# A change to a kernel

A Trainium2 kernel in Tile. Each change is traced through the code before it is run; then its result is given, and at the end why.

## The inputs

From the reference program:

~~~python
D_MODEL = 2048
BATCH = 1
SEQ = 256
DEPTH = 2
N_A_LAYERS = DEPTH // 2
N_B_LAYERS = DEPTH - N_A_LAYERS
CHUNK = 128
A_EXPAND = 2
A_WIDTH = A_EXPAND * D_MODEL
A_GROUPS = 8
A_GROUP_DIM = A_WIDTH // A_GROUPS
B_HEADS = 16
B_HEAD_DIM = D_MODEL // B_HEADS
B_WIDTH = B_HEADS * B_HEAD_DIM
Q_BLOCK = 128
DN_ALPHA = (2.0 * DEPTH) ** 0.25
DN_BETA = (8.0 * DEPTH) ** -0.25
LN_EPS = 1e-5
kernel_name = "yoco_gmlp_stickbreaking_deepnorm"
_drawn_inputs = setup_inputs
def setup_inputs(seed: int = 0) -> dict:
    key = jax.random.key(seed)
    ks = jax.random.split(key, 16)
    f32 = jnp.float32
    x = jax.random.normal(ks[0], (BATCH, SEQ, D_MODEL), f32)
    a_w_in = jax.random.normal(ks[1], (N_A_LAYERS, D_MODEL, 3 * A_WIDTH), f32) * D_MODEL ** -0.5
    a_b_in = 0.02 * jax.random.normal(ks[2], (N_A_LAYERS, 3 * A_WIDTH), f32)
    a_vln_g = 1.0 + 0.02 * jax.random.normal(ks[3], (N_A_LAYERS, A_WIDTH), f32)
    a_vln_b = 0.02 * jax.random.normal(ks[4], (N_A_LAYERS, A_WIDTH), f32)
    a_w_s = jax.random.normal(ks[5], (N_A_LAYERS, A_GROUPS, CHUNK, CHUNK), f32) * CHUNK ** -0.5
    a_b_s = 1.0 + 0.02 * jax.random.normal(ks[6], (N_A_LAYERS, A_GROUPS, CHUNK), f32)
    a_w_out = jax.random.normal(ks[7], (N_A_LAYERS, A_WIDTH, D_MODEL), f32) * (A_WIDTH ** -0.5 * DN_BETA)
    kv_w = jax.random.normal(ks[8], (D_MODEL, 2 * B_WIDTH), f32) * D_MODEL ** -0.5
    b_w_in = jax.random.normal(ks[9], (N_B_LAYERS, D_MODEL, 2 * B_WIDTH), f32) * D_MODEL ** -0.5
    b_w_out = jax.random.normal(ks[10], (N_B_LAYERS, B_WIDTH, D_MODEL), f32) * (B_WIDTH ** -0.5 * DN_BETA)
    ln_g = 1.0 + 0.02 * jax.random.normal(ks[11], (DEPTH, D_MODEL), f32)
    ln_b = 0.02 * jax.random.normal(ks[12], (DEPTH, D_MODEL), f32)
    return {"x": x, "a_w_in": a_w_in, "a_b_in": a_b_in, "a_vln_g": a_vln_g, "a_vln_b": a_vln_b,
            "a_w_s": a_w_s, "a_b_s": a_b_s, "a_w_out": a_w_out, "kv_w": kv_w,
            "b_w_in": b_w_in, "b_w_out": b_w_out, "ln_g": ln_g, "ln_b": ln_b}
def setup_inputs(seed=0):
    import zlib
    import numpy as np
    out = dict(_drawn_inputs(seed))
    spreads = {}
    factors = {'a_b_in': 8.0, 'a_vln_g': 8.0, 'a_vln_b': 8.0, 'a_b_s': 8.0}
    for name, (base, spread) in spreads.items():
        noise = np.random.default_rng([zlib.crc32(name.encode()), seed]).standard_normal(out[name].shape)
        drawn = base * np.exp(spread * noise) if base else spread * noise
        out[name] = __import__('jax').numpy.asarray(drawn.astype(out[name].dtype))
    for name, factor in factors.items():
        out[name] = (out[name] * factor).astype(out[name].dtype)
    return out
~~~

## The kernel

This version passes the check below.

~~~python
from contextlib import ExitStack
import concourse.bass as bass
import concourse.tile as tile
from concourse import mybir
from concourse.masks import make_identity
from concourse._compat import with_exitstack
F32 = mybir.dt.float32
F32R = mybir.dt.float32r
AF = mybir.ActivationFunctionType
ALU = mybir.AluOpType
PSUM = bass.MemoryType.PSUM
P = 128
D = 2048
S = 256
NTOK = S // P
AW = 4096
G = 8
NT = 512
KD = D // P
KA = AW // P
HEADS = 16
HPT = NT // P
ALPHA = 4.0 ** 0.25
EPS = 1e-5
SCALE = float(P) ** -0.5
CK = 2
WB = 5
TAIL = 7
WARM = 8
@with_exitstack
def trunk_kernel(ctx, tc, x, xT, w_in, b_in, vln_g, vln_b, w_sT, b_sT, w_out, kv_w, bw_in, bw_out, ln_g, ln_b, out):
    nc = tc.nc
    const = ctx.enter_context(tc.tile_pool(name="const", bufs=1))
    wraw = ctx.enter_context(tc.tile_pool(name="wraw", bufs=5))
    wspl = ctx.enter_context(tc.tile_pool(name="wspl", bufs=WB))
    big = ctx.enter_context(tc.tile_pool(name="big", bufs=20))
    bcp = ctx.enter_context(tc.tile_pool(name="bcp", bufs=3))
    small = ctx.enter_context(tc.tile_pool(name="small", bufs=4))
    ps_acc = ctx.enter_context(tc.tile_pool(name="ps_acc", bufs=4, space=PSUM))
    ps_aux = ctx.enter_context(tc.tile_pool(name="ps_aux", bufs=4, space=PSUM))
    uid = [0]
    def nm(s):
        uid[0] += 1
        return f"{s}_{uid[0]}"
    def big_tile(shape, dt, s):
        return big.tile(shape, dt, tag="big", name=nm(s))
    def aux(s):
        return ps_aux.tile([P, NT], F32, tag="aux", name=nm(s))
    def bcast(row, q=nc.gpsimd):
        t = bcp.tile([P, NT], F32, tag="bc", name=nm("bc"))
        q.dma_start(t, row.partition_broadcast(P))
        return t
    def split(hi, lo, src):
        nc.scalar.copy(hi, src)
        nc.vector.tensor_tensor(out=lo, in0=src, in1=hi.bitcast(F32), op=ALU.subtract)
    def mm3(acc, ah, al, bh, bl, start, stop, **kw):
        nc.tensor.matmul(acc, lhsT=ah, rhs=bh, start=start, stop=False, **kw)
        nc.tensor.matmul(acc, lhsT=ah, rhs=bl, start=False, stop=False, **kw)
        nc.tensor.matmul(acc, lhsT=al, rhs=bh, start=False, stop=stop, **kw)
    ident = const.tile([P, P], F32, name="ident")
    make_identity(nc, ident)
    zrow = big_tile([P, NT], F32, "zrow")
    nc.vector.memset(zrow, 0.0)
    eps_t = const.tile([P, 1], F32, name="eps_t")
    nc.vector.memset(eps_t, EPS)
    lut = small.tile([P, 1], F32, tag="lut", name="lut", bufs=1)
    nc.scalar.activation(lut, eps_t, AF.Gelu_apprx_tanh)
    wz = big_tile([P, NT], F32R, "wz")
    nc.vector.tensor_copy(wz, zrow)
    warm = aux("warm")
    for i in range(WARM):
        nc.tensor.matmul(warm, lhsT=wz[:, 0:P], rhs=wz, start=(i == 0), stop=(i == WARM - 1))
    xTh = const.tile([P, KD, S], F32R, name="xTh")
    xTl = const.tile([P, KD, S], F32R, name="xTl")
    def load_chunk(wv, c, col0, spill=False, ahead=None):
        r = wraw.tile([P, CK, NT], F32, tag="raw", name=nm("raw"))
        src = wv[:, c * CK : (c + 1) * CK, col0 : col0 + NT]
        if not ahead:
            nc.sync.dma_start(r, src)
        if spill:
            wh, wl = big_tile([P, CK, NT], F32R, "wh"), big_tile([P, CK, NT], F32R, "wl")
        else:
            wh = wspl.tile([P, CK, NT], F32R, tag="wh", name=nm("wh"))
            wl = wspl.tile([P, CK, NT], F32R, tag="wl", name=nm("wl"))
        if ahead:
            for j in range(CK):
                ahead(j - CK)
                nc.sync.dma_start(r[:, j, :], src[:, j, :])
                split(wh[:, j, :], wl[:, j, :], r[:, j, :])
        else:
            split(wh, wl, r)
        return wh, wl
    def gemm(w, col0, nk, stat, evac, tail=0, head=0, ahead=None, halves=False):
        accs = [ps_acc.tile([P, NT], F32, tag="acc", name=nm("acc")) for _ in range(NTOK)]
        wv = w.rearrange("(k p) n -> p k n", p=P)
        nch = nk // CK
        wh, wl = [None] * nch, [None] * nch
        def load(c):
            halve = halves and c == 0
            if ahead and not halve:
                ahead(c)
            wh[c], wl[c] = load_chunk(wv, c, col0, spill=nch - tail <= c < nch - WB, ahead=ahead if halve else None)
        def use(c, toks):
            for j in range(CK):
                k = c * CK + j
                sh, sl = stat(k)
                for tok in toks:
                    ts = slice(tok * P, (tok + 1) * P)
                    mm3(accs[tok], sh[:, ts], sl[:, ts], wh[c][:, j, :], wl[c][:, j, :],
                        start=(k == 0), stop=(k == nk - 1))
        both = list(range(NTOK))
        for c in range(head):
            load(c)
            use(c, [0])
        for c in range(head):
            use(c, [1])
        for c in range(head, nch - tail):
            load(c)
            use(c, both)
        for c in range(nch - tail, nch):
            load(c)
            use(c, [0])
        if tail:
            evac(0, accs[0])
            for c in range(nch - tail, nch):
                use(c, [1])
            evac(1, accs[1])
        else:
            for tok in both:
                evac(tok, accs[tok])
    def rsqrt_var(mv, s):
        ve = small.tile([P, 1], F32, tag="ve", name=nm("ve"))
        nc.vector.tensor_scalar(out=ve, in0=mv[:, 1:2], scalar1=EPS, scalar2=None, op0=ALU.add)
        sd = small.tile([P, 1], F32, tag="sd", name=nm("sd"))
        nc.scalar.activation(sd, ve, AF.Sqrt)
        y0 = small.tile([P, 1], F32, tag="y0", name=nm("y0"))
        nc.vector.reciprocal(y0, sd)
        t = small.tile([P, 1], F32, tag="nt", name=nm("nt"))
        nc.vector.tensor_scalar(out=t, in0=y0, scalar1=y0, scalar2=ve, op0=ALU.mult, op1=ALU.mult)
        t2 = small.tile([P, 1], F32, tag="nt2", name=nm("nt2"))
        nc.vector.tensor_scalar(out=t2, in0=t, scalar1=-0.5, scalar2=1.5, op0=ALU.mult, op1=ALU.add)
        y1 = small.tile([P, 1], F32, tag="y1", name=nm(s))
        nc.vector.tensor_tensor(out=y1, in0=y0, in1=t2, op=ALU.mult)
        return y1
    def aggregate(stats, s):
        mv = small.tile([P, 2], F32, tag="mv", name=nm("mv"))
        nc.vector.bn_aggr(mv, stats)
        return mv, rsqrt_var(mv, s)
    def ln_apply(dst, src, mv, rstd, g, b):
        nc.vector.scalar_tensor_tensor(out=dst, in0=src, scalar=mv[:, 0:1], in1=g, op0=ALU.subtract, op1=ALU.mult)
        nc.vector.scalar_tensor_tensor(out=dst, in0=dst, scalar=rstd, in1=b, op0=ALU.mult, op1=ALU.add)
    xTv = xT.rearrange("(k p) t -> p k t", p=P)
    def load_xT(a, b, q):
        xr = big_tile([P, b - a, S], F32, "xTr")
        q.dma_start(xr, xTv[:, a:b, :])
        for i in range(a, b, 2):
            e = min(i + 2, b)
            split(xTh[:, i:e, :], xTl[:, i:e, :], xr[:, i - a : e - a, :])
    def xstat(k):
        return xTh[:, k, :], xTl[:, k, :]
    def x_ahead(c):
        if c < 0:
            load_xT(c + CK, c + CK + 1, nc.scalar)
        else:
            load_xT(c * CK, (c + 1) * CK, nc.sync)
    vt = []
    vstats = const.tile([P, NTOK, G, 6], F32, name="vstats")
    for n in range(G):
        v = big_tile([P, NTOK, NT], F32, "v")
        vt.append(v)
        bias = []
        def ahead(c, n=n, bias=bias):
            if n == 0:
                x_ahead(c)
            if c == 5:
                bias.append(bcast(b_in[AW + n * NT : AW + (n + 1) * NT], nc.sync))
        def evac_v(tok, acc, v=v, bias=bias, n=n):
            nc.vector.tensor_tensor(out=v[:, tok, :], in0=acc, in1=bias[0], op=ALU.add)
            nc.scalar.activation(v[:, tok, :], v[:, tok, :], AF.Gelu_apprx_tanh)
            nc.vector.bn_stats(vstats[:, tok, n, :], v[:, tok, :])
        gemm(w_in, AW + n * NT, KD, xstat, evac_v, ahead=ahead, halves=n == 0)
    wsh = big_tile([P, G, P], F32R, "wsh")
    wsl = big_tile([P, G, P], F32R, "wsl")
    wsr = big_tile([P, G, P], F32, "wsr")
    nc.sync.dma_start(wsr, w_sT.rearrange("g s t -> s g t"))
    nc.gpsimd.affine_select(out=wsr, in_=wsr, pattern=[[0, G], [1, P]], base=0, channel_multiplier=-1,
                            compare_op=ALU.is_ge, fill=0.0)
    split(wsh, wsl, wsr)
    bs = const.tile([P, G], F32, name="bs")
    nc.sync.dma_start(bs, b_sT)
    vmv, vrs = [], []
    for tok in range(NTOK):
        m, r = aggregate(vstats[:, tok, :, :], f"vrs{tok}")
        m2 = const.tile([P, 2], F32, name=f"vmv{tok}")
        r2 = const.tile([P, 1], F32, name=f"vrstd{tok}")
        nc.vector.tensor_copy(m2, m)
        nc.vector.tensor_copy(r2, r)
        vmv.append(m2)
        vrs.append(r2)
    zTh, zTl = [], []
    for n in range(G):
        gam = bcast(vln_g[n * NT : (n + 1) * NT])
        bet = bcast(vln_b[n * NT : (n + 1) * NT])
        v = vt[n]
        vh = big_tile([P, NTOK, NT], F32R, "vh")
        vl = big_tile([P, NTOK, NT], F32R, "vl")
        for tok in range(NTOK):
            ln_apply(v[:, tok, :], v[:, tok, :], vmv[tok], vrs[tok], gam, bet)
            split(vh[:, tok, :], vl[:, tok, :], v[:, tok, :])
        u = big_tile([P, NTOK, NT], F32, "u")
        ubias = bcast(b_in[n * NT : (n + 1) * NT])
        def evac_u(tok, acc, u=u, bias=ubias, vh=vh, vl=vl, n=n):
            nc.vector.tensor_tensor(out=u[:, tok, :], in0=acc, in1=bias, op=ALU.add)
            nc.scalar.activation(u[:, tok, :], u[:, tok, :], AF.Gelu_apprx_tanh)
            mp = aux("mix")
            mm3(mp, wsh[:, n, :], wsl[:, n, :], vh[:, tok, :], vl[:, tok, :], True, True)
            nc.vector.scalar_tensor_tensor(out=u[:, tok, :], in0=mp, scalar=bs[:, n : n + 1], in1=u[:, tok, :],
                                           op0=ALU.add, op1=ALU.mult)
        gemm(w_in, n * NT, KD, xstat, evac_u)
        gt = big_tile([P, NTOK, NT], F32, "g")
        gbias = bcast(b_in[2 * AW + n * NT : 2 * AW + (n + 1) * NT])
        def evac_g(tok, acc, gt=gt, bias=gbias, u=u):
            nc.vector.tensor_tensor(out=gt[:, tok, :], in0=acc, in1=bias, op=ALU.add)
            nc.scalar.activation(gt[:, tok, :], gt[:, tok, :], AF.Silu)
            nc.vector.tensor_tensor(out=gt[:, tok, :], in0=gt[:, tok, :], in1=u[:, tok, :], op=ALU.mult)
        gemm(w_in, 2 * AW + n * NT, KD, xstat, evac_g)
        zh = big_tile([P, HPT, S], F32R, "zh")
        zl = big_tile([P, HPT, S], F32R, "zl")
        zTh.append(zh)
        zTl.append(zl)
        for half in range(2):
            tp = aux("ztp")
            for kk in range(2):
                for tok in range(NTOK):
                    c = (2 * half + kk) * P
                    nc.tensor.transpose(out=tp[:, (kk * NTOK + tok) * P : (kk * NTOK + tok + 1) * P],
                                        in_=gt[:, tok, c : c + P], identity=ident)
            hs = slice(2 * half, 2 * half + 2)
            split(zh[:, hs, :], zl[:, hs, :], tp.rearrange("p (k t) -> p k t", k=2))
    def residual_gemm(w, nk, stat, rt, layer, finish):
        stats = [small.tile([P, 4, 6], F32, tag=f"st{tok}", name=nm("st"), bufs=1) for tok in range(NTOK)]
        gb = []
        for n in range(4):
            last = n == 3
            def evac(tok, acc, n=n, last=last):
                r = rt[n][:, tok, :]
                with tc.high_priority():
                    nc.vector.scalar_tensor_tensor(out=r, in0=r, scalar=ALPHA, in1=acc, op0=ALU.mult, op1=ALU.add)
                    nc.vector.bn_stats(stats[tok][:, n, :], r)
                    if last:
                        mv, rstd = aggregate(stats[tok], "lrs")
                        finish(tok, mv, rstd, gb)
            if last:
                for m in range(4):
                    cs = slice(m * NT, (m + 1) * NT)
                    lt = big_tile([P, 2, NT], F32, "lgb")
                    g, b = lt[:, 0, :], lt[:, 1, :]
                    nc.gpsimd.dma_start(g, ln_g[layer, cs].partition_broadcast(P))
                    nc.gpsimd.dma_start(b, ln_b[layer, cs].partition_broadcast(P))
                    gb.append((g, b))
            gemm(w, n * NT, nk, stat, evac, tail=TAIL if last else 0)
    xv = x.rearrange("(c p) n -> p c n", p=P)
    rt = []
    for n in range(4):
        r = big_tile([P, NTOK, NT], F32, "r")
        nc.gpsimd.dma_start(r, xv[:, :, n * NT : (n + 1) * NT])
        rt.append(r)
    def finish1(tok, mv, rstd, gb):
        for m in range(4):
            g, b = gb[m]
            r = rt[m][:, tok, :]
            ln_apply(r, r, mv, rstd, g, b)
            tp = aux("xtp")
            for kk in range(4):
                nc.tensor.transpose(out=tp[:, kk * P : (kk + 1) * P], in_=r[:, kk * P : (kk + 1) * P], identity=ident)
            ks, ts = slice(4 * m, 4 * m + 4), slice(tok * P, (tok + 1) * P)
            split(xTh[:, ks, ts], xTl[:, ks, ts], tp.rearrange("p (k t) -> p k t", k=4))
    def zstat(k):
        return zTh[k // HPT][:, k % HPT, :], zTl[k // HPT][:, k % HPT, :]
    residual_gemm(w_out, KA, zstat, rt, 0, finish1)
    ntri = const.tile([P, P], F32R, name="ntri")
    nones = const.tile([P, P], F32R, name="nones")
    tri_f = small.tile([P, P], F32, tag="trif", name="tri_f", bufs=1)
    nc.vector.memset(tri_f, -1.0)
    nc.vector.tensor_copy(nones, tri_f)
    nc.gpsimd.affine_select(out=tri_f, in_=tri_f, pattern=[[-1, P]], base=0, channel_multiplier=1,
                            compare_op=ALU.is_ge, fill=0.0)
    nc.vector.tensor_copy(ntri, tri_f)
    att = ctx.enter_context(tc.tile_pool(name="att", bufs=1))
    SC = S + P
    zero = att.tile([P, P], F32, name="zero")
    nc.vector.memset(zero, 0.0)
    def padded(s):
        t = att.tile([P, NT], F32R, name=s)
        nc.vector.tensor_copy(t[:, 0:P], zero)
        return t
    sps = [(padded(f"sph{i}"), padded(f"spl{i}")) for i in range(2)]
    wts = [(padded(f"wth{i}"), padded(f"wtl{i}")) for i in range(HPT)]
    def scratch(s):
        return bcp.tile([P, NT], F32, tag="bc", name=nm(s))
    def diag(t):
        d = t[:, 0:S].rearrange("p (c w) -> p c w", w=P)
        nc.gpsimd.affine_select(out=d, in_=d, pattern=[[0, 2], [1, P]], base=-1, channel_multiplier=-1,
                                compare_op=ALU.is_ge, fill=0.0)
    kw = dict(skip_group_check=True)
    def gemm_T(w, col0, evac):
        accs = [ps_acc.tile([P, NT], F32, tag="acc", name=nm("acc")) for _ in range(2)]
        wv = w.rearrange("(k p) n -> p k n", p=P)
        for c in range(KD // CK):
            wh, wl = load_chunk(wv, c, col0)
            for i in range(HPT):
                o = accs[i // 2][:, (i % 2) * S : (i % 2 + 1) * S]
                for j in range(CK):
                    k = c * CK + j
                    cs = slice(i * P, (i + 1) * P)
                    mm3(o, wh[:, j, cs], wl[:, j, cs], xTh[:, k, :], xTl[:, k, :],
                        start=(k == 0 and i % 2 == 0), stop=(k == KD - 1), **kw)
        for i in range(2):
            evac(slice(2 * i, 2 * i + 2), accs[i].rearrange("p (h t) -> p h t", h=2))
    def scores(h, qT, kT):
        (qh, ql), (kh, kl) = qT, kT
        zp = aux("zp")
        mm3(zp[:, 0:S], kh[:, h, P:S], kl[:, h, P:S], qh[:, h, :], ql[:, h, :], True, False, **kw)
        mm3(zp[:, S : 2 * S], kh[:, h, 0:P], kl[:, h, 0:P], qh[:, h, :], ql[:, h, :], False, False, **kw)
        z = zp[:, P:NT]
        sp = scratch("sp")[:, 0:SC]
        nc.scalar.activation(sp, z, AF.Abs)
        nc.scalar.activation(sp, sp, AF.Exp, scale=-1.0)
        nc.scalar.activation(sp, sp, AF.Ln, bias=1.0)
        nc.vector.scalar_tensor_tensor(out=sp, in0=z, scalar=0.0, in1=sp, op0=ALU.max, op1=ALU.add)
        diag(sp)
        sph, spl = sps[h % 2]
        split(sph[:, P:NT], spl[:, P:NT], sp)
        for s_ in (sph, spl):
            nc.tensor.matmul(z, lhsT=ntri, rhs=s_[:, P:NT], start=False, stop=False, **kw)
        for s_ in (sph, spl):
            nc.tensor.matmul(zp[:, S : 2 * S], lhsT=nones, rhs=s_[:, 0:S], start=False, stop=s_ is spl, **kw)
        w = scratch("w")[:, 0:SC]
        nc.scalar.activation(w, z, AF.Exp)
        diag(w)
        wh, wl = wts[h]
        split(wh[:, P:NT], wl[:, P:NT], w)
    def weighted(i, v, sg, z2h, z2l):
        vh, vl = v
        op = aux("op")
        for hh in range(2):
            h = 2 * i + hh
            wh, wl = wts[h]
            hs = slice(h * P, (h + 1) * P)
            o = op[:, hh * S : (hh + 1) * S]
            mm3(o, vh[:, 0, hs], vl[:, 0, hs], wh[:, S:NT], wl[:, S:NT], hh == 0, False, **kw)
            mm3(o, vh[:, 1, hs], vl[:, 1, hs], wh[:, 0:S], wl[:, 0:S], False, hh == 1, **kw)
        z2 = scratch("z2").rearrange("p (h t) -> p h t", h=2)
        i2 = slice(2 * i, 2 * i + 2)
        nc.vector.tensor_tensor(out=z2, in0=op.rearrange("p (h t) -> p h t", h=2), in1=sg[:, i2, :], op=ALU.mult)
        split(z2h[:, i2, :], z2l[:, i2, :], z2)
    z2s = []
    for j in range(4):
        v = big_tile([P, NTOK, NT], F32R, "avh"), big_tile([P, NTOK, NT], F32R, "avl")
        gemm(kv_w, D + j * NT, KD, xstat, lambda tok, acc, v=v: split(v[0][:, tok, :], v[1][:, tok, :], acc),
             head=WB if j == 0 else 0)
        kT = big_tile([P, HPT, S], F32R, "kTh"), big_tile([P, HPT, S], F32R, "kTl")
        gemm_T(kv_w, j * NT, lambda i, acc, kT=kT: split(kT[0][:, i, :], kT[1][:, i, :], acc))
        qT = big_tile([P, HPT, S], F32R, "qTh"), big_tile([P, HPT, S], F32R, "qTl")
        def evac_q(i, acc, qT=qT):
            h, l = qT[0][:, i, :], qT[1][:, i, :]
            nc.scalar.mul(h, acc, SCALE)
            nc.vector.scalar_tensor_tensor(out=l, in0=acc, scalar=SCALE, in1=h.bitcast(F32), op0=ALU.mult, op1=ALU.subtract)
        gemm_T(bw_in, j * NT, evac_q)
        for h in range(HPT):
            scores(h, qT, kT)
        sg = big_tile([P, HPT, S], F32, "sg")
        gemm_T(bw_in, D + j * NT, lambda i, acc, sg=sg: nc.scalar.activation(sg[:, i, :], acc, AF.Silu))
        z2h, z2l = big_tile([P, HPT, S], F32R, "z2h"), big_tile([P, HPT, S], F32R, "z2l")
        z2s.append((z2h, z2l))
        for i in range(HPT // 2):
            weighted(i, v, sg, z2h, z2l)
    def z2stat(k):
        h, l = z2s[k // HPT]
        return h[:, k % HPT, :], l[:, k % HPT, :]
    ov = out.rearrange("(c p) n -> p c n", p=P)
    def finish2(tok, mv, rstd, gb):
        for m in range(4):
            g, b = gb[m]
            r = rt[m][:, tok, :]
            ln_apply(r, r, mv, rstd, g, b)
            nc.sync.dma_start(ov[:, tok, m * NT : (m + 1) * NT], r)
    residual_gemm(bw_out, KD, z2stat, rt, 1, finish2)
_INS = ["x", "xT", "w_in", "b_in", "vln_g", "vln_b", "w_sT", "b_sT", "w_out", "kv_w", "bw_in", "bw_out", "ln_g", "ln_b"]
def kernel(x, a_w_in, a_b_in, a_vln_g, a_vln_b, a_w_s, a_b_s, a_w_out, kv_w, b_w_in, b_w_out, ln_g, ln_b):
    import numpy as np
    import concourse.bacc as bacc
    from concourse.bass_utils import run_bass_kernel_spmd
    c = np.ascontiguousarray
    x = np.asarray(x)
    arrays = {
        "x": c(x[0]),
        "xT": c(x[0].T),
        "w_in": c(a_w_in[0]),
        "b_in": c(a_b_in[0]),
        "vln_g": c(a_vln_g[0]),
        "vln_b": c(a_vln_b[0]),
        "w_sT": c(np.asarray(a_w_s)[0].transpose(0, 2, 1)),
        "b_sT": c(np.asarray(a_b_s)[0].T),
        "w_out": c(a_w_out[0]),
        "kv_w": c(kv_w),
        "bw_in": c(b_w_in[0]),
        "bw_out": c(b_w_out[0]),
        "ln_g": c(ln_g),
        "ln_b": c(ln_b),
    }
    nc = bacc.Bacc("TRN2", target_bir_lowering=False, num_devices=1)
    args = [nc.dram_tensor(f"in_{n}", arrays[n].shape, mybir.dt.from_np(arrays[n].dtype), kind="ExternalInput").ap()
            for n in _INS]
    args.append(nc.dram_tensor("out_0", (S, D), F32, kind="ExternalOutput").ap())
    with tile.TileContext(nc, schedule_with_timeline_sim=True) as tc:
        trunk_kernel(tc, *args)
    r = run_bass_kernel_spmd(nc, [{f"in_{n}": arrays[n] for n in _INS}], core_ids=[0])
    return r.results[0]["out_0"].reshape(1, S, D)
~~~

## The check

Each version is built for the chip and then run in the instruction-level simulator with its race detector on. The run must end, and the outputs must be finite and agree with the reference within bounds. A version can fail by a data race, a semaphore race, a deadlock, NaN or inf, wrong values, a read of memory that it has not written, or a refusal by the build. The simulator fills memory that was never written with NaN and refuses most reads of bytes that still belong to an earlier tile. Tile gives a tile its slot at its first write; tiles of one tag take their slots in the order in which the code first writes them, while other ready work may be reordered; a deadlock over slots is found when the kernel is built. The race detector takes semaphore waits and drains, with what follows from them, as order. Queue order serves between TensorE's matmuls and transposes, except in the row-tile case below; on another engine it does not order a compute instruction's write after an earlier compute instruction's read, whatever the distance. It also counts as data races, when nothing orders them, two engines on one PSUM bank and 32-partition quadrant, reads included; two matmuls from different row tiles of one tiling mode into one bank and quadrant; and two Pool instructions in which different Q7 cores both read or both write the same 16 partitions, the cores being counted from each operand's start partition. A wait on an engine's compute instruction covers its earlier compute instructions. Most reads of SBUF or PSUM bytes last written under another tensor's name are refused, padding included.

## Change 1, to the kernel above

~~~diff
--- before.py
+++ after.py
@@ -25,15 +25,19 @@
 SCALE = float(P) ** -0.5
 CK = 2
 WB = 5
+HPINS = {6:(0,)}
 TAIL = 7
-WARM = 8
+HEAD = 7
+ACT_M = (1, 3)
+PINS = {4: (0, 1), 5: (2, 3)}
+WARM = 7
 @with_exitstack
-def trunk_kernel(ctx, tc, x, xT, w_in, b_in, vln_g, vln_b, w_sT, b_sT, w_out, kv_w, bw_in, bw_out, ln_g, ln_b, out):
+def trunk_kernel(ctx, tc, x, xT, w_in, b_in, vln_g, vln_b, w_sT, b_sT, w_out, kv_w, bw_in, bw_out, ln_g, ln_b, ln_gT, ln_bT, out):
     nc = tc.nc
     const = ctx.enter_context(tc.tile_pool(name="const", bufs=1))
     wraw = ctx.enter_context(tc.tile_pool(name="wraw", bufs=5))
     wspl = ctx.enter_context(tc.tile_pool(name="wspl", bufs=WB))
-    big = ctx.enter_context(tc.tile_pool(name="big", bufs=20))
+    big = ctx.enter_context(tc.tile_pool(name="big", bufs=26))
     bcp = ctx.enter_context(tc.tile_pool(name="bcp", bufs=3))
     small = ctx.enter_context(tc.tile_pool(name="small", bufs=4))
     ps_acc = ctx.enter_context(tc.tile_pool(name="ps_acc", bufs=4, space=PSUM))
@@ -54,9 +58,10 @@
         nc.scalar.copy(hi, src)
         nc.vector.tensor_tensor(out=lo, in0=src, in1=hi.bitcast(F32), op=ALU.subtract)
     def mm3(acc, ah, al, bh, bl, start, stop, **kw):
-        nc.tensor.matmul(acc, lhsT=ah, rhs=bh, start=start, stop=False, **kw)
+        first = nc.tensor.matmul(acc, lhsT=ah, rhs=bh, start=start, stop=False, **kw)
         nc.tensor.matmul(acc, lhsT=ah, rhs=bl, start=False, stop=False, **kw)
         nc.tensor.matmul(acc, lhsT=al, rhs=bh, start=False, stop=stop, **kw)
+        return first
     ident = const.tile([P, P], F32, name="ident")
     make_identity(nc, ident)
     zrow = big_tile([P, NT], F32, "zrow")
@@ -90,7 +95,7 @@
         else:
             split(wh, wl, r)
         return wh, wl
-    def gemm(w, col0, nk, stat, evac, tail=0, head=0, ahead=None, halves=False):
+    def gemm(w, col0, nk, stat, evac, tail=0, head=0, ahead=None, halves=False, cuts=1, after=None):
         accs = [ps_acc.tile([P, NT], F32, tag="acc", name=nm("acc")) for _ in range(NTOK)]
         wv = w.rearrange("(k p) n -> p k n", p=P)
         nch = nk // CK
@@ -99,19 +104,33 @@
             halve = halves and c == 0
             if ahead and not halve:
                 ahead(c)
-            wh[c], wl[c] = load_chunk(wv, c, col0, spill=nch - tail <= c < nch - WB, ahead=ahead if halve else None)
-        def use(c, toks):
+            wh[c], wl[c] = load_chunk(wv, c, col0, spill=nch - tail <= c < nch - WB or c < head - WB, ahead=ahead if halve else None)
+        full = [(slice(0, NT), accs[0])], [(slice(0, NT), accs[1])]
+        if cuts > 1:
+            w_ = NT // cuts
+            full = full[0], [(slice(i * w_, (i + 1) * w_), (aux("acc") if i else accs[1])[:, 0:w_]) for i in range(cuts)]
+        def use(c, toks, pieces=full):
+            first = None
             for j in range(CK):
                 k = c * CK + j
                 sh, sl = stat(k)
                 for tok in toks:
                     ts = slice(tok * P, (tok + 1) * P)
-                    mm3(accs[tok], sh[:, ts], sl[:, ts], wh[c][:, j, :], wl[c][:, j, :],
-                        start=(k == 0), stop=(k == nk - 1))
+                    for cs, acc in pieces[tok]:
+                        m = mm3(acc, sh[:, ts], sl[:, ts], wh[c][:, j, cs], wl[c][:, j, cs],
+                                start=(k == 0), stop=(k == nk - 1))
+                        first = first or m
+            return first
         both = list(range(NTOK))
         for c in range(head):
-            load(c)
-            use(c, [0])
+            if c < head - WB:
+                load(c)
+            else:
+                with tc.issue_after(after[0][0] if c < 5 else after[1][0]):
+                    load(c)
+            first = use(c, [0])
+            for m in HPINS.get(c, ()):
+                order(after[1][1][m], first)
         for c in range(head):
             use(c, [1])
         for c in range(head, nch - tail):
@@ -121,31 +140,41 @@
             load(c)
             use(c, [0])
         if tail:
-            evac(0, accs[0])
-            for c in range(nch - tail, nch):
-                use(c, [1])
-            evac(1, accs[1])
+            pins = evac(0, accs[0]) or {}
+            for cs, acc in full[1]:
+                for c in range(nch - tail, nch):
+                    first = use(c, [1], (None, [(cs, acc)]))
+                    for t in pins.get(c - (nch - tail), ()):
+                        order(t, first)
+                evac(1, acc, cs)
         else:
             for tok in both:
                 evac(tok, accs[tok])
-    def rsqrt_var(mv, s):
+    def order(*ins):
+        for a, b in zip(ins, ins[1:]):
+            tc.add_manual_dep(b.ins, a.ins.name,
+                              mybir.DependencyInfo(mybir.DependencyClass.NoSync, mybir.DependencyReason.DATA),
+                              reason="issue order")
+    def rsqrt_var(mv, s, fill=None):
         ve = small.tile([P, 1], F32, tag="ve", name=nm("ve"))
         nc.vector.tensor_scalar(out=ve, in0=mv[:, 1:2], scalar1=EPS, scalar2=None, op0=ALU.add)
         sd = small.tile([P, 1], F32, tag="sd", name=nm("sd"))
         nc.scalar.activation(sd, ve, AF.Sqrt)
         y0 = small.tile([P, 1], F32, tag="y0", name=nm("y0"))
-        nc.vector.reciprocal(y0, sd)
+        filler = fill() if fill else None
+        chain = [nc.vector.reciprocal(y0, sd)]
         t = small.tile([P, 1], F32, tag="nt", name=nm("nt"))
-        nc.vector.tensor_scalar(out=t, in0=y0, scalar1=y0, scalar2=ve, op0=ALU.mult, op1=ALU.mult)
+        chain.append(nc.vector.tensor_scalar(out=t, in0=y0, scalar1=y0, scalar2=ve, op0=ALU.mult, op1=ALU.mult))
         t2 = small.tile([P, 1], F32, tag="nt2", name=nm("nt2"))
-        nc.vector.tensor_scalar(out=t2, in0=t, scalar1=-0.5, scalar2=1.5, op0=ALU.mult, op1=ALU.add)
+        chain.append(nc.vector.tensor_scalar(out=t2, in0=t, scalar1=-0.5, scalar2=1.5, op0=ALU.mult, op1=ALU.add))
         y1 = small.tile([P, 1], F32, tag="y1", name=nm(s))
-        nc.vector.tensor_tensor(out=y1, in0=y0, in1=t2, op=ALU.mult)
-        return y1
-    def aggregate(stats, s):
+        chain.append(nc.vector.tensor_tensor(out=y1, in0=y0, in1=t2, op=ALU.mult))
+        order(*([filler] if filler else []), *chain)
+        return y1, chain[-1]
+    def aggregate(stats, s, fill=None):
         mv = small.tile([P, 2], F32, tag="mv", name=nm("mv"))
         nc.vector.bn_aggr(mv, stats)
-        return mv, rsqrt_var(mv, s)
+        return mv, *rsqrt_var(mv, s, fill and (lambda: fill(mv)))
     def ln_apply(dst, src, mv, rstd, g, b):
         nc.vector.scalar_tensor_tensor(out=dst, in0=src, scalar=mv[:, 0:1], in1=g, op0=ALU.subtract, op1=ALU.mult)
         nc.vector.scalar_tensor_tensor(out=dst, in0=dst, scalar=rstd, in1=b, op0=ALU.mult, op1=ALU.add)
@@ -190,7 +219,7 @@
     nc.sync.dma_start(bs, b_sT)
     vmv, vrs = [], []
     for tok in range(NTOK):
-        m, r = aggregate(vstats[:, tok, :, :], f"vrs{tok}")
+        m, r, _ = aggregate(vstats[:, tok, :, :], f"vrs{tok}")
         m2 = const.tile([P, 2], F32, name=f"vmv{tok}")
         r2 = const.tile([P, 1], F32, name=f"vrstd{tok}")
         nc.vector.tensor_copy(m2, m)
@@ -237,19 +266,24 @@
                                         in_=gt[:, tok, c : c + P], identity=ident)
             hs = slice(2 * half, 2 * half + 2)
             split(zh[:, hs, :], zl[:, hs, :], tp.rearrange("p (k t) -> p k t", k=2))
-    def residual_gemm(w, nk, stat, rt, layer, finish):
-        stats = [small.tile([P, 4, 6], F32, tag=f"st{tok}", name=nm("st"), bufs=1) for tok in range(NTOK)]
+    def residual_gemm(w, nk, stat, rt, layer, finish, fill=None, cuts=1):
+        groups = 3 + cuts
+        stats = [small.tile([P, groups, 6], F32, tag=f"st{tok}{cuts}", name=nm("st"), bufs=1) for tok in range(NTOK)]
         gb = []
         for n in range(4):
             last = n == 3
-            def evac(tok, acc, n=n, last=last):
-                r = rt[n][:, tok, :]
+            def evac(tok, acc, cs=slice(0, NT), n=n, last=last):
+                r = rt[n][:, tok, cs]
                 with tc.high_priority():
                     nc.vector.scalar_tensor_tensor(out=r, in0=r, scalar=ALPHA, in1=acc, op0=ALU.mult, op1=ALU.add)
-                    nc.vector.bn_stats(stats[tok][:, n, :], r)
-                    if last:
-                        mv, rstd = aggregate(stats[tok], "lrs")
-                        finish(tok, mv, rstd, gb)
+                    if last and cuts > 1 and tok == 0:
+                        for i in range(cuts):
+                            nc.vector.bn_stats(stats[tok][:, n + i, :], rt[n][:, tok, i * NT // cuts : (i + 1) * NT // cuts])
+                    else:
+                        nc.vector.bn_stats(stats[tok][:, n + cs.start * cuts // NT, :], r)
+                    if last and cs.stop == NT:
+                        mv, rstd, ins = aggregate(stats[tok], "lrs", fill and (lambda mv: fill(tok, mv, gb)))
+                        return finish(tok, mv, rstd, gb, ins)
             if last:
                 for m in range(4):
                     cs = slice(m * NT, (m + 1) * NT)
@@ -258,26 +292,52 @@
                     nc.gpsimd.dma_start(g, ln_g[layer, cs].partition_broadcast(P))
                     nc.gpsimd.dma_start(b, ln_b[layer, cs].partition_broadcast(P))
                     gb.append((g, b))
-            gemm(w, n * NT, nk, stat, evac, tail=TAIL if last else 0)
+            gemm(w, n * NT, nk, stat, evac, tail=TAIL if last else 0, cuts=cuts)
+        return gb
     xv = x.rearrange("(c p) n -> p c n", p=P)
     rt = []
     for n in range(4):
         r = big_tile([P, NTOK, NT], F32, "r")
         nc.gpsimd.dma_start(r, xv[:, :, n * NT : (n + 1) * NT])
         rt.append(r)
-    def finish1(tok, mv, rstd, gb):
+    gT = const.tile([P, KD], F32, name="gT")
+    bT = const.tile([P, KD], F32, name="bT")
+    nc.gpsimd.dma_start(gT, ln_gT)
+    nc.gpsimd.dma_start(bT, ln_bT)
+    anchor = []
+    def fill1(tok, mv, gb):
+        r = rt[0][:, tok, :]
+        return nc.vector.scalar_tensor_tensor(out=r, in0=r, scalar=mv[:, 0:1], in1=gb[0][0], op0=ALU.subtract, op1=ALU.mult)
+    def finish1(tok, mv, rstd, gb, ins):
+        last = []
+        anchor.append((ins.ins, last))
         for m in range(4):
+            r = rt[m][:, tok, :]
             g, b = gb[m]
-            r = rt[m][:, tok, :]
-            ln_apply(r, r, mv, rstd, g, b)
+            with tc.issue_after(ins.ins):
+                if m in ACT_M:
+                    nc.vector.tensor_scalar(out=r, in0=r, scalar1=mv[:, 0:1], scalar2=rstd, op0=ALU.subtract, op1=ALU.mult)
+                else:
+                    if m:
+                        nc.vector.scalar_tensor_tensor(out=r, in0=r, scalar=mv[:, 0:1], in1=g, op0=ALU.subtract, op1=ALU.mult)
+                    nc.vector.scalar_tensor_tensor(out=r, in0=r, scalar=rstd, in1=b, op0=ALU.mult, op1=ALU.add)
             tp = aux("xtp")
             for kk in range(4):
-                nc.tensor.transpose(out=tp[:, kk * P : (kk + 1) * P], in_=r[:, kk * P : (kk + 1) * P], identity=ident)
+                c = slice(kk * P, (kk + 1) * P)
+                t = nc.tensor.transpose(out=tp[:, c], in_=r[:, c], identity=ident)
+            last.append(t)
+            if m in ACT_M:
+                xf = bcp.tile([P, NT], F32, tag="bc", name=nm("xf"))
+                for kk in range(4):
+                    c, k = slice(kk * P, (kk + 1) * P), 4 * m + kk
+                    nc.scalar.activation(xf[:, c], tp[:, c], AF.Identity, scale=gT[:, k : k + 1], bias=bT[:, k : k + 1])
+                tp = xf
             ks, ts = slice(4 * m, 4 * m + 4), slice(tok * P, (tok + 1) * P)
             split(xTh[:, ks, ts], xTl[:, ks, ts], tp.rearrange("p (k t) -> p k t", k=4))
+        return {c: [last[m] for m in ms] for c, ms in PINS.items()}
     def zstat(k):
         return zTh[k // HPT][:, k % HPT, :], zTl[k // HPT][:, k % HPT, :]
-    residual_gemm(w_out, KA, zstat, rt, 0, finish1)
+    gb0 = residual_gemm(w_out, KA, zstat, rt, 0, finish1, fill=fill1)
     ntri = const.tile([P, P], F32R, name="ntri")
     nones = const.tile([P, P], F32R, name="nones")
     tri_f = small.tile([P, P], F32, tag="trif", name="tri_f", bufs=1)
@@ -288,14 +348,13 @@
     nc.vector.tensor_copy(ntri, tri_f)
     att = ctx.enter_context(tc.tile_pool(name="att", bufs=1))
     SC = S + P
-    zero = att.tile([P, P], F32, name="zero")
+    zero = att.tile([P, 2, P], F32, name="zero")
     nc.vector.memset(zero, 0.0)
     def padded(s):
-        t = att.tile([P, NT], F32R, name=s)
-        nc.vector.tensor_copy(t[:, 0:P], zero)
-        return t
-    sps = [(padded(f"sph{i}"), padded(f"spl{i}")) for i in range(2)]
-    wts = [(padded(f"wth{i}"), padded(f"wtl{i}")) for i in range(HPT)]
+        t = big_tile([P, 2, NT], F32R, s)
+        nc.vector.tensor_copy(t[:, :, 0:P], zero)
+        return t[:, 0, :], t[:, 1, :]
+    sps, wts = [], []
     def scratch(s):
         return bcp.tile([P, NT], F32, tag="bc", name=nm(s))
     def diag(t):
@@ -358,7 +417,10 @@
     for j in range(4):
         v = big_tile([P, NTOK, NT], F32R, "avh"), big_tile([P, NTOK, NT], F32R, "avl")
         gemm(kv_w, D + j * NT, KD, xstat, lambda tok, acc, v=v: split(v[0][:, tok, :], v[1][:, tok, :], acc),
-             head=WB if j == 0 else 0)
+             head=HEAD if j == 0 else 0, after=anchor)
+        if j == 0:
+            sps += [padded("sp_hl") for _ in range(2)]
+            wts += [padded("wt_hl") for _ in range(HPT)]
         kT = big_tile([P, HPT, S], F32R, "kTh"), big_tile([P, HPT, S], F32R, "kTl")
         gemm_T(kv_w, j * NT, lambda i, acc, kT=kT: split(kT[0][:, i, :], kT[1][:, i, :], acc))
         qT = big_tile([P, HPT, S], F32R, "qTh"), big_tile([P, HPT, S], F32R, "qTl")
@@ -367,6 +429,11 @@
             nc.scalar.mul(h, acc, SCALE)
             nc.vector.scalar_tensor_tensor(out=l, in0=acc, scalar=SCALE, in1=h.bitcast(F32), op0=ALU.mult, op1=ALU.subtract)
         gemm_T(bw_in, j * NT, evac_q)
+        if j == 0:
+            for m in ACT_M:
+                (g, b), r = gb0[m], rt[m]
+                for t, op in ((g, ALU.mult), (b, ALU.add)):
+                    nc.vector.tensor_tensor(out=r, in0=r, in1=t.unsqueeze(1).to_broadcast([P, NTOK, NT]), op=op)
         for h in range(HPT):
             scores(h, qT, kT)
         sg = big_tile([P, HPT, S], F32, "sg")
@@ -379,14 +446,20 @@
         h, l = z2s[k // HPT]
         return h[:, k % HPT, :], l[:, k % HPT, :]
     ov = out.rearrange("(c p) n -> p c n", p=P)
-    def finish2(tok, mv, rstd, gb):
-        for m in range(4):
-            g, b = gb[m]
-            r = rt[m][:, tok, :]
-            ln_apply(r, r, mv, rstd, g, b)
-            nc.sync.dma_start(ov[:, tok, m * NT : (m + 1) * NT], r)
-    residual_gemm(bw_out, KD, z2stat, rt, 1, finish2)
-_INS = ["x", "xT", "w_in", "b_in", "vln_g", "vln_b", "w_sT", "b_sT", "w_out", "kv_w", "bw_in", "bw_out", "ln_g", "ln_b"]
+    def fill2(tok, mv, gb):
+        r = rt[0][:, tok, :]
+        return nc.vector.scalar_tensor_tensor(out=r, in0=r, scalar=mv[:, 0:1], in1=gb[0][0], op0=ALU.subtract, op1=ALU.mult)
+    def finish2(tok, mv, rstd, gb, ins):
+        with tc.issue_after(ins.ins):
+            for m in range(4):
+                g, b = gb[m]
+                r = rt[m][:, tok, :]
+                if m:
+                    nc.vector.scalar_tensor_tensor(out=r, in0=r, scalar=mv[:, 0:1], in1=g, op0=ALU.subtract, op1=ALU.mult)
+                nc.vector.scalar_tensor_tensor(out=r, in0=r, scalar=rstd, in1=b, op0=ALU.mult, op1=ALU.add)
+                nc.sync.dma_start(ov[:, tok, m * NT : (m + 1) * NT], r)
+    residual_gemm(bw_out, KD, z2stat, rt, 1, finish2, fill=fill2, cuts=2)
+_INS = ["x", "xT", "w_in", "b_in", "vln_g", "vln_b", "w_sT", "b_sT", "w_out", "kv_w", "bw_in", "bw_out", "ln_g", "ln_b", "ln_gT", "ln_bT"]
 def kernel(x, a_w_in, a_b_in, a_vln_g, a_vln_b, a_w_s, a_b_s, a_w_out, kv_w, b_w_in, b_w_out, ln_g, ln_b):
     import numpy as np
     import concourse.bacc as bacc
@@ -408,6 +481,8 @@
         "bw_out": c(b_w_out[0]),
         "ln_g": c(ln_g),
         "ln_b": c(ln_b),
+        "ln_gT": c(np.asarray(ln_g)[0].reshape(KD, P).T),
+        "ln_bT": c(np.asarray(ln_b)[0].reshape(KD, P).T),
     }
     nc = bacc.Bacc("TRN2", target_bir_lowering=False, num_devices=1)
     args = [nc.dram_tensor(f"in_{n}", arrays[n].shape, mybir.dt.from_np(arrays[n].dtype), kind="ExternalInput").ap()
~~~

### Trace

1. The hunks in order.
- Constants: `HEAD = 7`, `PINS`, `HPINS`, `ACT_M`; `WARM` 8 to 7; two inputs `ln_gT`, `ln_bT`; `big` 20 to 26 slots.
- `mm3` returns its first matmul.
- `gemm` gains `cuts`, `after`, `full`, `pieces`, head spills and pins.
- `order` is new; `rsqrt_var` and `aggregate` gain a filler and return the chain's last instruction.
- `residual_gemm` gains `cuts` and split statistics, and returns `gb`. The stats tags become `st{tok}{cuts}`.
- `gT`, `bT`, `fill1` and a new `finish1` with an affine step on ScalarE through `xf` (tag `bc`).
- `zero` doubles; `padded` moves from `att` to `big`, inside `j == 0`.
- `rt[1]` and `rt[3]` get gamma and beta later; `finish2` is reworked and called with `cuts=2`.

2. Space, in bytes per partition.
- const: ident 512, xTh and xTl 32768, vstats 384, ntri and nones 1024, gT and bT 128, eps, bs, two vmv and two vrstd 192, so 35008.
- wraw 5*4096 = 20480. wspl 10*4096 = 40960. big 26*4096 = 106496. bcp 3*2048 = 6144.
- small: seven tags times 4 slots times 32 = 896, lut 32, stats 2*96 + 2*128 = 448, trif 512, so 1888.
- att: 1024.
- Sum 212000, against about 212,800. The Trainium skill's SBUF page gives about 208 KiB usable after the descriptor scratch. The tiles fit, with about 800 bytes left.

3. Slots of `big`, a possible build deadlock.
- Group phase at n=7: z 16, wsh and wsl 2, u and g 2, plus briefly vh and vl. This stays under 26.
- Layer 0 residual: z 16, r 4, lgb 4 make 24. Spilled chunks 9 and 10 need 4 more. Chunks 0..7 use both tokens and release z pairs 0..3 (8 slots) before chunk 9 is needed, and those uses depend on no spill. No cycle.
- Head at `j == 0`: c = 0, 1 spill (4 tiles), with z freed by the end of the tail. Then padded 6, v 2, k 2, q 2, r 4, lgb 2 (m = 1, 3) make 18.
- At j=3: r 4, padded 6, z2 8, v, k and q 6, sg 1 make 25. This fits 26.
- wspl head chunks 2..6 take 5 slots, which is `WB`; the tail's chunks 11..15 leave them after their token-1 uses. The order is consistent.

4. Do the pins form a cycle? `order(t, first)` places the transposes of token 0, m = 0, 1, before tail chunk 4 of token 1, and m = 2, 3 before chunk 5. Those transposes need `finish1(0)`, whose inputs are accs[0] and earlier stats, not any token-1 tail matmul. Four aux slots serve the four `xtp` tiles, and their splits depend on nothing later. `HPINS` puts token 1's m = 0 transpose before head chunk 6, and that transpose needs only the tail's end. VectorE's subtractions in the loads under `issue_after` hang behind the Newton chain's last instruction, which precedes them in the code. No cycle.

5. `fill1` and `finish1`. For m=0, `fill1` computes (r - mean)*g once and `finish1` does only the second step, since `if m:` skips the first. For m = 1, 3: (r - mean)*rstd, transpose, then `Identity` with `gT[:, k]`, where k = 4m+kk. `reshape(KD, P).T` puts feature k*128+p at [p, k], which is the right column after the transpose. ScalarE reads PSUM and writes SBUF, which is legal, and `xf` is wholly written by kk 0..3. Later `rt[m]` is multiplied by g and then b is added, broadcast over tokens, before layer 1 reads it. Correct.

6. `padded`: `t[:, :, 0:P]` gets zeros of [P, 2, 128], and `split` writes `[P:NT]` in `scores`. `sps` and `wts` are filled at `j == 0` before the first `scores`. `nones` reads `s_[:, 0:S]`, so both the padding and the data are written under this tile. This closes.

7. `cuts=2` in the last residual, tail call n=3. `full[1]` is [(0:256, accs[1][:, 0:256]), (256:512, aux[:, 0:256])]. Each piece starts its own bank with `start=(k == 0)` and is evacuated by `evac(1, acc, cs)`, so r and acc are both 256 wide. The stats indices are 3 + 0 and 3 + 256*2//512 = 4. Token 0 writes groups 3 and 4 through its loop. With groups = 5, everything is filled for n=3.

8. Does the same hold for n = 0, 1, 2? The call is `gemm(w, n * NT, nk, stat, evac, tail=TAIL if last else 0, cuts=cuts)`: `tail` is conditional on `last`, `cuts` is not. So n=0 also enters `if cuts > 1:`, and `full[1]` is again two pieces. The loop `for c in range(head, nch - tail)` runs c = 0..7 with `use(c, both)` and the default `pieces=full`. For token 1, at k=0 and likewise up to k=15, `mm3` writes accs[1] columns 0:256 with weights 0:256, and the aux tile's columns 0:256 with weights 256:512.

9. Who reads them? `tail` is 0, so the branch taken is `for tok in both: evac(tok, accs[tok])`. For tok=1, cs defaults to `slice(0, NT)`, so `r = rt[0][:, 1, 0:512]` and `in1=acc` is all 512 columns of accs[1]. Columns 256:512 of that tile have no writer: no matmul names them, and the aux tile holding the real sums is never read. The start matmul clears only has_written bits, not data, as the Trainium skill's PSUM page says, so it is no write either. The `acc` tag's 4 banks have been used since the first gemm, so those bytes belong to an earlier accumulator tile. The simulator refuses the read.

10. Could anything hide it? Slots and shapes agree (512 against 512), so the build has nothing to object to. Tile orders the read after the matmuls of its own tile and does not check coverage. The first residual has `cuts=1`, where `full[1]` is the whole accs[1], so it is clean. Fault reached at layer 1, n=0, tok=1.

11. Remaining place: `finish2` under `issue_after` also traces sync DMAs, but the edge applies only on VectorE's own engine. The DMA reads r after its write through Tile's dependency.

12. Weighing. Space is tight but adds up, and no slot cycle was found. The certain fault, on every schedule, is the VectorE evacuation of accs[1] columns 256:512 in the second residual product for n=0, never written in that tile. Were the read allowed, the output would be wrong values. The forecast is a refused read of stale PSUM.

Verdict before the run: it reads memory that it has not written, or goes out of bounds (chance of passing: 3 in 100).

### Result

The version read memory that it had not written, or went out of bounds.

~~~text
RuntimeError: Attempt to read data for psum tensor acc_1543_9660 (id: 155) accessed memory that's potentially conflicting with
  - acc_1470_9035 (line 366, id: 145)
~~~

## Trying a fix

Step 9 found this fault: acc_1543_9660 is the full-width accumulator read, and acc_1470_9035, allocated at line 366 in `gemm_T`, is the earlier owner. The repair must confine `cuts` to the product with a tail; the `gemm` call does so without touching the last product.

~~~diff
--- before.py
+++ after.py
@@ -293,5 +293,5 @@
                     nc.gpsimd.dma_start(b, ln_b[layer, cs].partition_broadcast(P))
                     gb.append((g, b))
-            gemm(w, n * NT, nk, stat, evac, tail=TAIL if last else 0, cuts=cuts)
+            gemm(w, n * NT, nk, stat, evac, tail=TAIL if last else 0, cuts=cuts if last else 1)
         return gb
     xv = x.rearrange("(c p) n -> p c n", p=P)
~~~

For n = 0, 1 and 2 the token-1 matmuls again cover all 512 columns that `evac` reads. At n = 3 both 256-wide pieces are evacuated separately. No tile is added. The remaining risk is a value fault hidden so far: `bn_aggr` must weight three groups of 512 and two of 256 by their counts, and the deferred gamma and beta must match. Both look right, so a pass is likely. Chance of passing: 90 in 100.

The patched version passed the check.

The run confirms that values agree, which also answers the forecast's doubts over `bn_aggr` and the deferred gamma and beta; the patched version was not run on a chip. The patch cures the fault and keeps the split product whole. "The repair must confine `cuts`" is too strong: the `else` branch of `gemm` could instead evacuate each piece of `full[1]`, keeping the split at n = 0, 1 and 2, if the statistics are regrouped as well. With the index `n + cs.start * cuts // NT` as it stands, the second piece of n = 0 and the first piece of n = 1 would both go to group 1, and the later would overwrite the earlier.

## Why change 1 failed

The deciding rule, that most reads of bytes still owned by an earlier tile are refused, comes from the check. Before the change, `mm3` wrote each `accs[tok]` at its full width, so every evacuation read columns that its own product had written.

A chip would be harmed (not run): the evacuation adds stale PSUM and drops the sums held in the aux tile.

The trace in hindsight. The trace's forecast of a refused read was right. Step 8 decided it by noticing that `tail` depends on `last` and `cuts` does not; step 9 followed the full-width read to columns with no writer. Step 2's total recounts to 212000 bytes with about 800 left, and step 3's counts of 18 and 25 also hold. The patched version keeps `big` at 26 slots and the pins as they were, and it passes, so no slot or pin deadlock arises in it.

To carry over. When a helper splits an accumulator into pieces under one parameter and evacuates piece by piece under another, run each call's parameter pair by hand and compare the columns written in each tile with the columns read.
